# A change to a kernel

A Trainium2 kernel in raw Bass. Each change is traced through the code before it is run; then its result is given, and at the end why.

## The inputs

From the reference program:

~~~python
D_MODEL = 1024
BATCH = 1
SEQ = 256
DEPTH = 2
D_FF = 2816
NORM_EPS = 1e-6
N_BRANCH = 4
GDN_HEADS = 4
GDN_DK = 64
GDN_DV = 64
GDN_CONV = 4
GDN_CHUNK = 64
S5_GROUPS = 16
S5_GROUP_WIDTH = 16
S5_STATE = 64
S5_WIDTH = S5_GROUPS * S5_GROUP_WIDTH
LRU_WIDTH = 256
LRU_BLOCKS = 4
LRU_BLOCK_WIDTH = LRU_WIDTH // LRU_BLOCKS
LRU_CONV = 4
LRU_C = 8.0
RET_HEADS = 4
RET_DK = 64
RET_DV = 64
RET_CHUNK = 128
ROPE_BASE = 10000.0
BRANCH_WIDTH = 256
IN_SPLITS = (
    GDN_HEADS * (2 * GDN_DK + GDN_DV),
    GDN_HEADS * GDN_DV,
    GDN_HEADS,
    GDN_HEADS,
    S5_WIDTH,
    LRU_WIDTH,
    LRU_WIDTH,
    RET_HEADS * RET_DK,
    RET_HEADS * RET_DK,
    RET_HEADS * RET_DV,
    RET_HEADS * RET_DV,
    N_BRANCH * D_MODEL,
)
N_IN = sum(IN_SPLITS)
kernel_name = "hybrid_gdn_s5_rglru_retnet_macaron"
F32 = jnp.float32
~~~

The reference program's inputs, by name, type and shape:

~~~text
x: float32 [1, 256, 1024]
positions: int32 [1, 256]
ffn1_norm: float32 [2, 1024]
ffn1_w_gate: float32 [2, 1024, 2816]
ffn1_w_up: float32 [2, 1024, 2816]
ffn1_w_down: float32 [2, 2816, 1024]
mix_norm: float32 [2, 1024]
w_in: float32 [2, 1024, 6920]
gdn_conv_w: float32 [2, 4, 768]
gdn_a_log: float32 [2, 4]
gdn_dt_bias: float32 [2, 4]
gdn_norm_w: float32 [2, 64]
s5_lambda_re: float32 [2, 16, 64]
s5_lambda_im: float32 [2, 16, 64]
s5_b_re: float32 [2, 16, 64, 16]
s5_b_im: float32 [2, 16, 64, 16]
s5_c_re: float32 [2, 16, 16, 64]
s5_c_im: float32 [2, 16, 16, 64]
s5_d: float32 [2, 16, 16]
s5_log_dt: float32 [2, 16]
s5_w_glu: float32 [2, 256, 256]
s5_b_glu: float32 [2, 256]
lru_conv_w: float32 [2, 4, 256]
lru_conv_b: float32 [2, 256]
lru_w_a: float32 [2, 4, 64, 64]
lru_b_a: float32 [2, 256]
lru_w_i: float32 [2, 4, 64, 64]
lru_b_i: float32 [2, 256]
lru_lambda: float32 [2, 256]
ret_norm_w: float32 [2, 256]
w_branch: float32 [2, 4, 256, 1024]
w_out: float32 [2, 1024, 1024]
ffn2_norm: float32 [2, 1024]
ffn2_w_gate: float32 [2, 1024, 2816]
ffn2_w_up: float32 [2, 1024, 2816]
ffn2_w_down: float32 [2, 2816, 1024]
final_norm: float32 [1024]
~~~

## The kernel

This version passes the check below. Parts that the changes do not touch are left out, as marked.

~~~python
import math
import numpy as np
import concourse.bass as bass
from concourse import mybir
from contextlib import ExitStack
F32 = mybir.dt.float32
F32R = mybir.dt.float32r
ALU = mybir.AluOpType
ACT = mybir.ActivationFunctionType
P = 128
SEQ, DM, DFF, DEPTH = 256, 1024, 2816, 2
KD = DM // P
# ... lines 13 to 16 left out
NST = 8
# ... lines 18 to 22 left out
GELU_C = math.sqrt(2.0 / math.pi)
# ... lines 24 to 31 left out
for _name, _n in [("n1", 8), ("nm", 8), ("n2", 8), ("gconv", 24), ("dtb", 1), ("alog", 1), ("gnorm", 1),
                  ("lre", 8), ("lim", 8), ("ldt", 8), ("s5d", 2), ("bglu", 2), ("lconv", 8), ("lcb", 2),
                  ("lba", 2), ("lbi", 2), ("lam", 2), ("rnorm", 2), ("sbr", 256), ("sbi", 256),
                  ("scr", 256), ("sci", 256), ("wglu", 512), ("wa", 256), ("wi", 256)]:
# ... lines 36 to 40 left out
for _name, _n in [("ident", 128), ("one", 1), ("bo", 128), ("incl", 128), ("lev", 128 * LEVELS), ("perm", 128),
                  ("rmask", 4 * 256),
                  ("freq", 1), ("fnorm", 8)]:
# ... lines 44 to 46 left out
PROJ = ["ba", "qkv0", "qkv1", "qkv2", "lx", "ly", "su", "z", "rq", "rk", "rg", "rv"]
SLAB = 53152
DOWN_K = [(0, 8), (8, 15), (15, 22)]
def _pieces():
    out = []
    def pair(name):
        out.extend([(f"{name}.0", 8, None), (f"{name}.1", 8, name)])
    def ffn(f):
        for m in range(MF):
            pair(f"gu{f}_{m}")
        for j in range(4):
            for o in range(2):
                for n, (a, b) in enumerate(DOWN_K):
                    out.append((f"dn{f}_{j}.{3 * o + n}", b - a, f"dn{f}_{j}" if (o, n) == (1, 2) else None))
    ffn(1)
    for name in PROJ:
        if name == "ba":
            out.append(("ba.0", 8, "ba"))
        else:
            pair(name)
    for i in range(16):
# ... lines 68 to 74 stand in the diff
PIECES = _pieces()
PIECE_INDEX = {name: i for i, (name, _, _) in enumerate(PIECES)}
UNIT_PIECES = {}
for _i, (_name, _, _) in enumerate(PIECES):
    UNIT_PIECES.setdefault(_name.split(".")[0], []).append(_i)
UNIT_ORDER = list(UNIT_PIECES)
PIECE_AT = {}
_at = 0
for _name, _n, _ in PIECES:
    PIECE_AT[_name] = _at
# ... lines 85 to 91 stand in the diff
        + [(f"mg{m}{ab}", "dve") for m in range(KD) for ab in "ab"] + [(f"wo{i}", "dve") for i in range(4)]
        + [("ssq2", "act")] + [(f"gu2_{m}", "dve") for m in range(MF)] + [(f"dn2_{j}", "dve") for j in range(4)])
LEVEL_UNITS = [()] + [("xt", "ty")] * (LEVELS - 2) + [("ty",)]
SIDE = ([("lr", "act"), ("li", "act"), ("l2q", "act"), ("l2k", "act"), ("rowt", "act"), ("ktr", "dve"), ("vtr", "dve"),
         ("eb", "act")]
        + [(n, "dve") for n in ("gb0", "gb1", "kk0", "bb0", "kk1", "bb1", "qk0", "qk1")]
# ... lines 98 to 110 stand in the diff
        self.index = {name: i for i, (name, _) in enumerate(order)}
    def bank(self, name):
        return self.banks[self.index[name] % len(self.banks)]
    def ready(self, name):
        return self.index[name] + 1
    def previous(self, name):
        i = self.index[name] - len(self.banks)
        return self.order[i] if i >= 0 else None
    def taken(self, name):
        i = self.index[name]
        return sum(1 for _, e in self.order[:i + 1] if e == self.order[i][1])
def trunk(nc, weights, params, consts, positions, x_in, y_out):
    ctx = ExitStack()
    with ctx:
# ... lines 125 to 138 left out
        xh, xl = two("xh", KD, dt=F32R), two("xl", KD, dt=F32R)
# ... lines 140 to 146 left out
        griffin = wide[:, 30:32, :]
# ... lines 148 to 151 left out
        zz, su, ly = two("zz"), two("su"), two("ly")
        lxp = two("lxp", 2, SEQ + 3)
        ret = two("ret", 8)
        rq, rk, rg, rv = (ret[:, 2 * i:2 * i + 2, :] for i in range(4))
# ... lines 156 to 170 left out
        tmpA, tmpB, tmpC, tmpD, tmpE, tmpF = (two("tmp" + c) for c in "ABCDEF")
# ... lines 172 to 174 left out
        ropec, ropes = two("ropec", 1)[:, 0, :], two("ropes", 1)[:, 0, :]
# ... lines 176 to 181 left out
        psum = [ctx.enter_context(nc.psum_tensor(f"bank{i}", [P, 512], F32)) for i in range(8)]
        main = Units(MAIN, psum[0:4])
        side = Units(SIDE, psum[4:7])
        ybank = psum[7]
# ... lines 186 to 188 left out
        def S(name):
            if name not in per_layer:
                per_layer[name] = nc.alloc_semaphore(name)
            return per_layer[name]
        def par_(name, a=0, b=None):
            lo, hi = PCOLS[name]
            return par[:, lo + a:(lo + b if b is not None else hi)]
        def cst_(name, a=0, b=None):
            lo, hi = CCOLS[name]
            return cst[:, lo + a:(lo + b if b is not None else hi)]
        def halves(ap, n=2):
            return ap.rearrange("p (k t) -> p k t", k=n)
        def over(ap, n):
            return ap.unsqueeze(1).to_broadcast([P, n, ap.shape[-1]])
        ident, bo = cst_("ident"), cst_("bo")
# ... lines 204 to 212 left out
        hba, hbi, hbg = small[:, 156:158], small[:, 158:160], small[:, 160:162]
# ... lines 214 to 226 left out
        with nc.Block() as block:
# ... lines 228 to 241 left out
                def link(ins):
                    n[0] += 1
                    ins.then_inc(once["pre_dve"], 1)
                    dve.wait_ge(once["pre_dve"], n[0])
# ... lines 246 to 258 left out
            def _(act):
                act.wait_ge(once["pre_dve"], 2 + 2 * 7)
                nc.scalar.activation(ropes, tmpC[:, 0, :], ACT.Sin)
                nc.scalar.activation(ropec, tmpC[:, 1, :], ACT.Sin).then_inc(once["pre_act"], 1)
        with nc.Fori(0, DEPTH) as layer:
            with nc.Block() as block:
                @block.sync
                def _(sp):
                    sp.dma_start(par[:], params[bass.ds(layer, 1), :, :].rearrange("a p n -> (a p) n")).then_inc(S("par"), 16)
                    for i, (name, n, _) in enumerate(PIECES):
# ... lines 269 to 271 left out
                        src = weights[bass.ds(layer, 1), at:at + P * P * n].rearrange("a (p n) -> (a p) n", p=P)
                        sp.dma_start(slot(raw, i), src).then_inc(S(f"raw{i % RAW_SLOTS}"), 16)
                @block.tensor
                def _(pe):
                    mm = nc.tensor.matmul
                    def piece(name):
                        i = PIECE_INDEX[name]
                        pe.wait_ge(*low_ready(i))
                        return [slot(ring, i).rearrange("p (k m) -> p k m", m=P) for ring in (whi, wlo)]
                    def product(out, w, a, start, stop):
                        mm(out, w[0], a[0], start=start, stop=False)
                        mm(out, w[0], a[1], start=False, stop=False)
                        return mm(out, w[1], a[0], start=False, stop=stop)
                    def main_bank(name):
                        if main.previous(name):
                            who = main.previous(name)
                            pe.wait_ge(S(f"main_{who[1]}"), main.taken(who[0]))
                        return main.bank(name)
                    def side_bank(name):
                        if side.previous(name):
                            who = side.previous(name)
                            pe.wait_ge(S(f"side_{who[1]}"), side.taken(who[0]))
                        return side.bank(name)
                    def ssq(unit, which):
                        ps = main_bank(unit)
                        for k in range(KD):
                            if k % 2 == 0:
# ... lines 299 to 321 stand in the diff
                            for o in range(2):
                                for n, (k0, k1) in enumerate(DOWN_K):
                                    wh, wl = piece(f"{unit}.{3 * o + n}")
                                    for m in range(k0, k1):
                                        if j == 0 and o == 0:
                                            pe.wait_ge(S("hidden"), MF * (f - 1) + m + 1)
                                        last = product(ps[:, o * SEQ:(o + 1) * SEQ], (wh[:, m - k0, :], wl[:, m - k0, :]),
                                                       (hh[:, m, :], hl[:, m, :]), m == 0, m == MF - 1)
                                    if (o, n) != (1, 2):
                                        last.then_inc(S("part"), 1)
                            last.then_inc(S("main"), 1)
# ... lines 333 to 339 stand in the diff
                    for o in range(2):
                        wh, wl = piece(f"rv.{o}")
                        for j in range(2):
                            c, q = slice(j * P, (j + 1) * P), j * SEQ + o * P
                            for k in range(KD):
                                last = product(ps[:, q:q + P], (xh[:, k, c], xl[:, k, c]), (wh[:, k, :], wl[:, k, :]), k == 0, k == KD - 1)
                        last.then_inc(S("main" if o else "part"), 1)
                    def gate(i):
                        pair(f"g{i}")
# ... lines 349 to 357 left out
                    for unit, q0, ev in (("l2q", 0, 1), ("l2k", 2, 2)):
                        pe.wait_ge(S("qk_sq"), ev)
# ... lines 360 to 413 left out
                    def s5_out(s):
# ... lines 415 to 419 left out
                        mm(o, par_("sci", s * 32, s * 32 + 32), xs[:, 1, :], start=False, stop=True, tile_position=(0, q)).then_inc(S("s5y"), 1)
                    pe.wait_ge(S("main_act"), main.taken("su"))
                    for lv in range(LEVELS):
                        for hp in range(2):
# ... lines 424 to 427 left out
                            if lv == 1:
                                pe.wait_ge(S("side_act"), side.taken(f"t{hp}_0"))
                            if lv > 1:
                                pe.wait_ge(S("side_dve"), side.taken(f"xt{hp}_{lv - 1}"))
# ... lines 432 to 440 left out
                        for hp in range(2):
                            if lv:
                                pe.wait_ge(S("side_act"), side.taken(f"t{hp}_{lv}"))
                            if lv > 1:
                                pe.wait_ge(S("side_dve"), side.taken(f"ty{hp}_{lv - 1}"))
                            for n in LEVEL_UNITS[lv]:
                                ps = side_bank(f"{n}{hp}_{lv}")
                                for i in range(4):
                                    t, j = i // 2, i % 2
                                    a, b = (my, mt) if n == "xt" else (mt, my)
                                    last = mm(ps[:, i * P:(i + 1) * P], a[:, hp, t, j, :], b[:, hp, t, j, :], start=True, stop=True)
                                last.then_inc(S("side"), 1)
                        if lv < 4:
                            s5_in(2 * lv)
                            s5_in(2 * lv + 1)
# ... lines 456 to 467 stand in the diff
                        t, hp = h // 2, h % 2
                        for j in range(2):
                            o = j * 256 + h * DH
                            last = mm(ps[:, o:o + DH], my[:, hp, t, j, :], vb[:, j, h * DH:(h + 1) * DH], start=True, stop=True)
                    last.then_inc(S("side"), 1)
                    ps = side_bank("w")
                    for h in range(NH):
                        t, hp = h // 2, h % 2
                        for j in range(2):
                            o = t * SEQ + j * P
                            last = mm(ps[64 * hp:64 * hp + 64, o:o + P], kbe[:, j, h * DH:(h + 1) * DH], my[:, hp, t, j, :], start=True, stop=True)
                    last.then_inc(S("side"), 1)
                    def state_up(n):
                        j, r = n // 2, slice(64 * (n % 2), 64 * (n % 2) + 64)
                        if n == 0:
                            pe.wait_ge(S("side_act"), side.taken("u"))
                        else:
                            pe.wait_ge(S("side_dve"), side.taken(f"ws{n}"))
# ... lines 486 to 489 left out
                    def from_state(n):
                        r0 = 64 * (n % 2)
                        c = slice(64 * n, 64 * n + 64)
                        pe.wait_ge(S("side_dve"), side.taken(f"su{n - 1}"))
                        pe.wait_ge(S("side_act"), side.taken("w"))
                        ps = side_bank(f"ws{n}")
                        for t in range(2):
                            last = mm(ps[r0:r0 + 64, t * P:(t + 1) * P], wT[:, t, c], state[:, t, :], start=True, stop=True)
                        last.then_inc(S("side"), 1)
                        ps = side_bank(f"oi{n}")
                        for t in range(2):
                            last = mm(ps[:, t * 64:(t + 1) * 64], state[:, t, :], qdec[:, t, c], start=True, stop=True)
                        last.then_inc(S("side"), 1)
                    def scores(h):
                        t, r = h // 2, slice(64 * (h % 2), 64 * (h % 2) + 64)
# ... lines 505 to 521 stand in the diff
                    ps = side_bank("ro")
                    for h in range(NH):
                        t, q = h // 2, 64 * (h % 2)
                        v = slice(h * DH, (h + 1) * DH)
# ... lines 526 to 539 stand in the diff
                        for h in range(NH):
# ... lines 541 to 559 stand in the diff
                        wh, wl = piece(f"mg{m}.0")
                        for ab in range(2):
                            ps = main_bank(f"mg{m}{'ab'[ab]}")
                            for n2 in range(2):
                                n = 2 * ab + n2
                                for k in range(2):
# ... lines 566 to 573 stand in the diff
                def _(act):
                    A = nc.scalar.activation
                    chain = [0]
                    def link(ins):
                        chain[0] += 1
                        ins.then_inc(S("act"), 1)
                        act.wait_ge(S("act"), chain[0])
                    split = [0]
                    def split_to(n):
                        for i in range(split[0], min(n, len(PIECES))):
# ... lines 584 to 588 left out
                    def ahead(unit):
                        split_to(UNIT_PIECES[unit][-1] + 3)
                    def square(which, j):
                        if which:
                            act.wait_ge(S("main_dve"), main.taken((f"dn1_{j}", f"wo{j}")[which - 1]))
                        A(squared[:, 2 * j:2 * j + 2, :], x[:, 2 * j:2 * j + 2, :], ACT.Square).then_inc(S("squares"), 1)
                    def high_inputs(which):
                        for k in range(KD):
                            act.wait_ge(S("xf"), which * KD + k + 1)
                            A(xh[:, k, :], flat8[:, k, :], ACT.Copy).then_inc(S("xh"), 1)
                    def high_merged():
                        for k in range(KD):
                            split_to(UNIT_PIECES[f"mg{k}"][-1] + 4)
                            act.wait_ge(S("summed"), k + 1)
                            A(xh[:, k, :], ret[:, k, :], ACT.Copy).then_inc(S("sum_high"), 1)
                    def rms(unit, which):
                        act.wait_ge(S("main"), main.ready(unit))
                        A(tmpA[:, 0, :], main.bank(unit)[:, 0:SEQ], ACT.Sqrt, bias=eps_col, scale=1.0 / DM).then_inc(S("main_act"), 1)
                        high_inputs(which)
                    def high_hidden(f, m):
                        act.wait_ge(S("main_dve"), main.taken(f"gu{f}_{m}"))
                        A(hh[:, m, :], tmpC[:, m % 2, :], ACT.Copy).then_inc(S("hh"), 1)
                    def silus(f, ms):
                        for m in ms:
                            ahead(f"gu{f}_{m}")
                            act.wait_ge(S("main"), main.ready(f"gu{f}_{m}"))
# ... lines 615 to 678 left out
                    A(mx_sq[:, 0:2, :], qkv[:, 0:2, :], ACT.Square, scale=0.5).then_inc(S("qk_sq"), 1)
                    A(mx_sq[:, 2:4, :], qkv[:, 2:4, :], ACT.Square, scale=0.5).then_inc(S("qk_sq"), 1)
                    def gate(i):
                        ahead(f"g{i}")
                        act.wait_ge(S("main"), main.ready(f"g{i}"))
                        if i == 11:
                            act.wait_ge(S("s5x"), 8)
                        if i == 15:
                            act.wait_ge(S("branch2"), 1)
                        A(gates[:, 2 * i:2 * i + 2, :], halves(main.bank(f"g{i}")[:]), ACT.Tanh, scale=0.5).then_inc(S("main_act"), 1)
                    for unit, dst, hb in (("lr", tmpB, hba), ("li", tmpD, hbi)):
                        act.wait_ge(S("side"), side.ready(unit))
                        A(dst[:, 0, :], side.bank(unit)[:, 0:SEQ], ACT.Tanh, scale=0.5, bias=hb[:, 0:1])
                        A(dst[:, 1, :], side.bank(unit)[:, SEQ:512], ACT.Tanh, scale=0.5, bias=hb[:, 1:2]).then_inc(S("side_act"), 1)
                    act.wait_ge(S("log_a"), 1)
                    A(tmpF, tmpC, ACT.Exp, scale=2.0)
                    A(tmpE, tmpC, ACT.Tanh, scale=-1.0).then_inc(S("lru_t"), 1)
                    act.wait_ge(S("lru_t"), 1)
                    A(tmpC, tmpC, ACT.Exp).then_inc(S("lru_a"), 1)
                    gate(0)
                    for unit, dst in (("l2q", mx_sq[:, 0:2, :]), ("l2k", mx_sq[:, 2:4, :])):
                        act.wait_ge(S("side"), side.ready(unit))
                        A(dst, halves(side.bank(unit)[:]), ACT.Sqrt, scale=float(DH), bias=eps_col).then_inc(S("side_act"), 1)
                    act.wait_ge(S("lru_q"), 1)
                    A(tmpE, tmpE, ACT.Sqrt, scale=0.25).then_inc(S("lru_m"), 1)
                    gate(1)
                    act.wait_ge(S("side"), side.ready("rowt"))
                    A(rowT, halves(side.bank("rowt")[:, 0:SEQ]), ACT.Identity).then_inc(S("side_act"), 1)
                    act.wait_ge(S("gelu_in"), 1)
                    A(tmpD, tmpD, ACT.Tanh, scale=GELU_C).then_inc(S("gelu_t"), 1)
                    act.wait_ge(S("side"), side.ready("eb"))
                    A(egb, halves(side.bank("eb")[:]), ACT.Exp).then_inc(S("side_act"), 1)
                    gate(2)
                    for hp in range(2):
                        act.wait_ge(S("side_dve"), side.taken(f"gb{hp}"))
                        A(flat(dec)[:, hp, :], flat(dec)[:, hp, :], ACT.Exp).then_inc(S("dec"), 1)
                    gate(3)
                    gate(4)
                    for lv in range(LEVELS):
                        for hp in range(2):
# ... lines 719 to 724 stand in the diff
                    A(wT, halves(side.bank("w")[:]), ACT.Identity).then_inc(S("side_act"), 1)
                    gate(11)
# ... lines 727 to 756 stand in the diff
                        square(2, i)
                    rms("ssq2", 2)
                    silus(2, range(MF))
                    for j in range(4):
                        ahead(f"dn2_{j}")
                @block.gpsimd
                def _(pool):
                    tt = nc.gpsimd.tensor_tensor
                    def low_parts(names):
                        for i in [i for i in BY_POOL if PIECES[i][0].split(".")[0] in names]:
                            pool.wait_ge(S("high"), i + 1)
                            tt(slot(wlo, i), slot(raw, i), r32(slot(whi, i)), ALU.subtract).then_inc(S("low_pool"), 1)
                    def level_blocks(lv):
                        for hp in range(2):
                            if lv == 0:
                                pool.wait_ge(S("side_dve"), side.taken(f"qk{hp}"))
                            elif lv == 1:
                                pool.wait_ge(S("y_first"), hp + 1)
                            else:
                                pool.wait_ge(S("side"), side.ready(f"t{hp}_{lv - 1}"))
                            tt(lowc[:, hp].rearrange("p t j c -> p (t j) c"), low[:, hp].rearrange("p t j c -> p (t j) c"),
                               over(cst_("lev", lv * P, (lv + 1) * P), 4), ALU.mult).then_inc(S("lowc"), 1)
                    def s5_back(s):
                        ss, xs = (tmpC, tmpD)[s % 2], (tmpE, tmpF)[s % 2]
                        pool.wait_ge(S("s5s"), s + 1)
                        if s >= 1:
                            pool.wait_ge(S("s5x"), s)
                        if s >= 2:
                            pool.wait_ge(S("s5y"), s - 1)
                        tt(xs, ss, over(cosE[:, s, :], 2), ALU.mult)
                        tt(s5n, ss, over(sinE[:, s, :], 2), ALU.mult).then_inc(S("pool"), 1)
# ... lines 788 to 793 left out
                    def link(ins):
                        chain[0] += 1
                        ins.then_inc(S("turn_step"), 1)
                        pool.wait_ge(S("turn_step"), chain[0])
                    pool.wait_ge(S("normed"), KD)
# ... lines 799 to 814 left out
                    for hp in range(2):
                        pool.wait_ge(S("lowc"), hp + 1)
                        tt(my[:, hp].rearrange("p t j c -> p (t j) c"), over(ident, 4), lowc[:, hp].rearrange("p t j c -> p (t j) c"),
                           ALU.subtract).then_inc(S("y_first"), 1)
                    for lv in range(LEVELS):
                        if lv + 1 < LEVELS:
                            level_blocks(lv + 1)
                        if lv + 2 == LEVELS:
                            pool.wait_ge(S("lowc"), 2 * LEVELS)
                            nc.gpsimd.memset(state, 0.0).then_inc(S("state_zero"), 1)
# ... lines 825 to 830 stand in the diff
                        pool.wait_ge(S("sum_high"), m + 1)
                        tt(xl[:, m, :], ret[:, m, :], r32(xh[:, m, :]), ALU.subtract).then_inc(S("merged"), 1)
                @block.vector
                def _(dve):
                    V = nc.vector
                    chain = [0]
                    def link(ins):
                        chain[0] += 1
                        ins.then_inc(S("dve"), 1)
                        dve.wait_ge(S("dve"), chain[0])
                    split = [0]
# ... lines 842 to 846 left out
                    def ahead(unit):
                        split_to(UNIT_PIECES[unit][-1] + 3)
                    def low_input(which, k):
                        dve.wait_ge(S("xh"), which * KD + k + 1)
                        V.tensor_tensor(xl[:, k, :], flat8[:, k, :], r32(xh[:, k, :]), ALU.subtract).then_inc(S("normed"), 1)
                    def normed(unit, which, wname):
                        dve.wait_ge(S("main_act"), main.taken(unit))
                        link(V.reciprocal(tmpA[:, 1, :], tmpA[:, 0, :]))
                        for k in range(KD):
                            V.scalar_tensor_tensor(flat8[:, k, :], x[:, k, :], par_(wname, k, k + 1), tmpA[:, 1, :], ALU.mult, ALU.mult).then_inc(S("xf"), 1)
# ... lines 857 to 859 left out
                    def low_hidden(f, m):
                        dve.wait_ge(S("hh"), MF * (f - 1) + m + 1)
                        V.tensor_tensor(hl[:, m, :], tmpC[:, m % 2, :], r32(hh[:, m, :]), ALU.subtract).then_inc(S("hidden"), 1)
                    def up(f, ms):
                        for m in ms:
# ... lines 865 to 869 left out
                            V.tensor_tensor(tmpC[:, m % 2, :], tmpB[:, m % 2, :], ps[:, SEQ:512], ALU.mult).then_inc(S("main_dve"), 1)
# ... lines 871 to 1053 left out
                    def branch(n, src):
                        link(V.tensor_copy(brh[:, n], src))
                        V.tensor_tensor(brl[n], src, r32(brh[:, n]), ALU.subtract).then_inc(S(f"branch{n}"), 1)
# ... lines 1057 to 1059 left out
                    for hp in range(2):
# ... lines 1061 to 1067 left out
                        last.then_inc(S("side_dve"), 1)
                    tj = lambda m, hp: m[:, hp].rearrange("p t j c -> p (t j) c")
                    for hp in range(2):
                        dve.wait_ge(S("dec"), hp + 1)
                        link(V.tensor_tensor(tj(dec, hp), tj(dec, hp), over(cst_("incl"), 4), ALU.mult))
                        dve.wait_ge(S("side"), side.ready(f"kk{hp}"))
                        V.tensor_tensor(flat(low)[:, hp, :], side.bank(f"kk{hp}")[:], flat(dec)[:, hp, :], ALU.mult).then_inc(S("side_dve"), 1)
                        dve.wait_ge(S("side_dve"), side.taken(f"kk{hp}"))
                        dve.wait_ge(S("side"), side.ready(f"bb{hp}"))
                        V.tensor_tensor(flat(low)[:, hp, :], side.bank(f"bb{hp}")[:], flat(low)[:, hp, :], ALU.mult).then_inc(S("side_dve"), 1)
                    ahead("g3")
                    for hp in range(2):
                        dve.wait_ge(S("side"), side.ready(f"qk{hp}"))
                        V.tensor_tensor(flat(attn)[:, hp, :], side.bank(f"qk{hp}")[:], flat(dec)[:, hp, :], ALU.mult).then_inc(S("side_dve"), 1)
                    def s5_state(s):
                        ps = halves(side.bank(f"pq{s}")[:])
                        dve.wait_ge(S("side"), side.ready(f"pq{s}"))
                        if s:
                            dve.wait_ge(S("s5s"), s)
                        V.tensor_tensor(tmpA, ps, over(cosE[:, s, :], 2), ALU.mult)
                        V.tensor_tensor(tmpB, ps, over(sinE[:, s, :], 2), ALU.mult).then_inc(S("side_dve"), 1)
                        dve.wait_ge(S("side_dve"), side.taken(f"pq{s}"))
# ... lines 1090 to 1096 left out
                        V.tensor_tensor_scan(ss[:, 1, :], mag, tmpA[:, 1, :], 0.0, ALU.mult, ALU.add).then_inc(S("s5s"), 1)
                    dve.wait_ge(S("tables"), 2)
                    ahead("g4")
                    for lv in range(LEVELS):
                        ahead(f"g{5 + lv}")
                        for hp in range(2):
                            for n in LEVEL_UNITS[lv]:
                                m = mx if n == "xt" else my
                                unit = f"{n}{hp}_{lv}"
                                dve.wait_ge(S("side"), side.ready(unit))
                                V.tensor_tensor(flat(m)[:, hp, :], flat(m)[:, hp, :], side.bank(unit)[:], ALU.subtract).then_inc(S("side_dve"), 1)
# ... lines 1108 to 1122 stand in the diff
                        for t in range(2):
                            for hp in range(2):
                                r, c = slice(64 * hp, 64 * hp + 64), slice(64 * hp, 64 * hp + 64)
                                pc = slice(t * P + 64 * hp, t * P + 64 * hp + 64)
# ... lines 1127 to 1133 left out
                        last.then_inc(S("side_dve"), 1)
                    def values(n):
                        r, j = slice(64 * (n % 2), 64 * (n % 2) + 64), n // 2
                        dve.wait_ge(S("side"), side.ready(f"ws{n}"))
                        V.tensor_tensor(uu[r, j, :], uu[r, j, :], side.bank(f"ws{n}")[r, 0:256], ALU.subtract).then_inc(S("side_dve"), 1)
                    def masked(h):
                        dve.wait_ge(S("side"), side.ready(f"sc{h}"))
                        mask = cst_("rmask", SEQ * h, SEQ * (h + 1))
                        V.tensor_tensor(scm[:, h, 0:SEQ], side.bank(f"sc{h}")[:, 0:SEQ], mask, ALU.mult)
                        V.tensor_tensor(scm[:, h, SEQ:384], side.bank(f"sc{h}")[:, SEQ:384], mask[:, 0:P], ALU.mult).then_inc(S("side_dve"), 1)
                    ahead("g11")
# ... lines 1145 to 1173 stand in the diff
                        ps = halves(side.bank(f"oa{j}")[:, 0:256])
                        if j == 0:
                            V.tensor_copy(go[:, :, 0:64], ps[:, :, 0:64])
# ... lines 1177 to 1184 stand in the diff
                    link(last)
# ... lines 1186 to 1200 stand in the diff
                        a, b = ((tmpA, tmpB), (tmpC, tmpD))[m % 2]
                        dve.wait_ge(S("main_dve"), main.taken(f"mg{m}b"))
                        link(V.tensor_tensor(a, a, b, ALU.add))
                        V.tensor_tensor(ret[:, m, :], a[:, 0, :], a[:, 1, :], ALU.add).then_inc(S("summed"), 1)
                    for m in range(KD):
                        ahead(f"mg{m}")
                        pair_ab = ((tmpA, tmpB), (tmpC, tmpD))[m % 2]
                        if m >= 2:
                            dve.wait_ge(S("summed"), m - 1)
                        for ab, t in enumerate(pair_ab):
                            unit = f"mg{m}{'ab'[ab]}"
                            dve.wait_ge(S("main"), main.ready(unit))
                            V.scalar_tensor_tensor(t, gbr[:, 2 * ab:2 * ab + 2, m, :], 1.0, halves(main.bank(unit)[:]), ALU.add, ALU.mult).then_inc(S("main_dve"), 1)
# ... lines 1214 to 1223 left out
        with nc.Block() as block:
            @block.scalar
            def _(act):
                nc.scalar.activation(flat8, x, ACT.Square).then_inc(once["fin_act"], 1)
                act.wait_ge(once["fin_pe"], 1)
                nc.scalar.activation(tmpA[:, 0, :], psum[0][:, 0:SEQ], ACT.Sqrt, bias=eps_col, scale=1.0 / DM).then_inc(once["fin_act"], 1)
# ... lines 1230 to 1236 left out
            def _(dve):
                dve.wait_ge(once["fin_act"], 2)
                nc.vector.reciprocal(tmpA[:, 1, :], tmpA[:, 0, :]).then_inc(once["fin_dve"], 1)
# ... lines 1240 to 1248 left out
def _weight_stream(a, l):
    def tiles(w):
# ... lines 1251 to 1253 left out
    def pair(name, w):
        for o in range(w.shape[1]):
            out[f"{name}.{o}"] = w[:, o]
# ... lines 1257 to 1267 left out
    ba = np.zeros((DM, P), np.float32)
# ... lines 1269 to 1271 left out
    pair("ba", tiles(ba))
# ... lines 1273 to 1279 left out
    wo = tiles(a["w_out"][l])
# ... lines 1281 to 1328 left out
def _constants(fnorm):
# ... lines 1330 to 1343 left out
    perm = np.zeros((P, P))
# ... lines 1345 to 1378 left out
~~~

## The check

Each version is built for the chip and then run in the instruction-level simulator with its race detector on. The run must end, and the outputs must be finite and agree with the reference within bounds. A version can fail by a data race, a semaphore race, a deadlock, NaN or inf, wrong values, a read of memory that it has not written, or a refusal by the build. The simulator fills memory that was never written with NaN and refuses most reads of bytes that still belong to an earlier tile.

## Change 1, to the kernel above

~~~diff
--- before.py
+++ after.py
@@ -68,7 +68,8 @@
         pair(f"g{i}")
     for m in range(KD):
         out.append((f"mg{m}.0", 8, f"mg{m}b"))
-    for i in range(4):
+    out.extend((f"wo{i}.{o}", 8, f"wo{i}" if o else None) for o in range(2) for i in range(2))
+    for i in range(2, 4):
         pair(f"wo{i}")
     ffn(2)
     return out
@@ -85,7 +86,8 @@
     _at += P * P * _n
 LAYER_FLOATS = _at
 BY_POOL = [i for i, (_n, _, _) in enumerate(PIECES)
-           if _n.startswith("mg") or (_n.split(".")[0] in PROJ[1:] + ["g0", "g1", "g2", "g3"] and _n.endswith(".1"))]
+           if _n.startswith("mg") or (_n.split(".")[0] in PROJ[1:] + ["g0", "g1", "g2", "g3"] and _n.endswith(".1"))
+           or _n in [f"g{_k}.1" for _k in range(11, 16)]]
 BY_DVE = [i for i in range(len(PIECES)) if i not in BY_POOL]
 MAIN = ([("ssq1", "act")] + [(f"gu1_{m}", "dve") for m in range(MF)] + [(f"dn1_{j}", "dve") for j in range(4)]
         + [("ssqm", "act")] + [(n, "act") for n in PROJ] + [(f"g{i}", "act") for i in range(16)]
@@ -98,13 +100,14 @@
         + [u for lv in range(LEVELS) for u in
            ([(f"t0_{lv}", "act"), (f"t1_{lv}", "act")]
             + [(f"{n}{hp}_{lv}", "dve") for hp in range(2) for n in LEVEL_UNITS[lv]]
-            + [(f"pq{s}", "dve") for s in ([2 * lv, 2 * lv + 1] if lv < 4 else [])])]
-        + [("rotq", "dve"), ("rotk", "dve"), ("u", "act"), ("w", "act"),
+            + [(f"pq{s}", "dve") for s in ([2 * lv, 2 * lv + 1] if lv < 4 else [])]
+            + ([("rotq", "dve"), ("rotk", "dve")] if lv == 4 else []))]
+        + [("u", "act"), ("w", "act"),
            ("su0", "dve"), ("sc0", "dve"), ("sc1", "dve"),
            ("ws1", "dve"), ("oi1", "act"), ("su1", "dve"), ("sc2", "dve"), ("sc3", "dve"),
            ("ws2", "dve"), ("oi2", "act"), ("su2", "dve"), ("ro", "act"),
-           ("ws3", "dve"), ("oi3", "act"), ("rm", "dve"), ("oa0", "dve"), ("oa1", "dve"),
-           ("rv2", "act"), ("gs", "act"), ("glu", "act")])
+           ("ws3", "dve"), ("oi3", "act"), ("glu", "act"), ("rm", "dve"),
+           ("oa0", "dve"), ("oa1", "dve"), ("rv2", "act"), ("gs", "act")])
 class Units:
     def __init__(self, order, banks):
         self.order, self.banks = order, banks
@@ -299,23 +302,21 @@
                                 pe.wait_ge(S("squares"), which * 4 + k // 2 + 1)
                             last = mm(ps[:, 0:SEQ], ones, squared[:, k, :], start=(k == 0), stop=(k == KD - 1))
                         last.then_inc(S("main"), 1)
-                    def pair(unit, normed=None, merged=False):
-                        ps = main_bank(unit)
+                    def half(unit, o, arrival=None):
+                        ps = main_bank(unit) if o == 0 else main.bank(unit)
+                        wh, wl = piece(f"{unit}.{o}")
+                        for k in range(KD):
+                            if arrival is not None and o == 0:
+                                pe.wait_ge(S(arrival[0]), arrival[1] + k + 1)
+                            last = product(ps[:, o * SEQ:(o + 1) * SEQ], (wh[:, k, :], wl[:, k, :]), (xh[:, k, :], xl[:, k, :]),
+                                           k == 0, k == KD - 1)
+                        last.then_inc(S("main" if PIECES[PIECE_INDEX[f"{unit}.{o}"]][2] else "part"), 1)
+                    def pair(unit, arrival=None):
                         for o in range(len(UNIT_PIECES[unit])):
-                            wh, wl = piece(f"{unit}.{o}")
-                            for k in range(KD):
-                                if normed is not None and o == 0:
-                                    pe.wait_ge(S("normed"), normed * KD + k + 1)
-                                if merged and o == 0:
-                                    pe.wait_ge(S("merged"), k + 1)
-                                last = product(ps[:, o * SEQ:(o + 1) * SEQ], (wh[:, k, :], wl[:, k, :]), (xh[:, k, :], xl[:, k, :]),
-                                               k == 0, k == KD - 1)
-                            if o == 0 and unit != "ba":
-                                last.then_inc(S("part"), 1)
-                        last.then_inc(S("main"), 1)
+                            half(unit, o, arrival)
                     def ffn(f, which):
                         for m in range(MF):
-                            pair(f"gu{f}_{m}", which if m == 0 else None)
+                            pair(f"gu{f}_{m}", ("normed", which * KD) if m == 0 else None)
                         for j in range(4):
                             unit = f"dn{f}_{j}"
                             ps = main_bank(unit)
@@ -333,7 +334,7 @@
                     ssq("ssq1", 0)
                     ffn(1, 0)
                     ssq("ssqm", 1)
-                    pair("ba", normed=1)
+                    pair("ba", ("normed", KD))
                     for unit in PROJ[1:11]:
                         pair(unit)
                     ps = main_bank("rv")
@@ -456,12 +457,13 @@
                         if 0 < lv < 5:
                             s5_out(2 * lv - 2)
                             s5_out(2 * lv - 1)
-                    pe.wait_ge(S("main_act"), main.taken("rv"))
-                    for unit, src in (("rotq", rq), ("rotk", rk)):
-                        ps = side_bank(unit)
-                        for t in range(2):
-                            last = mm(ps[:, t * SEQ:(t + 1) * SEQ], cst_("perm"), src[:, t, :], start=True, stop=True)
-                        last.then_inc(S("side"), 1)
+                        if lv == 4:
+                            pe.wait_ge(S("main_act"), main.taken("rv"))
+                            for unit, src in (("rotq", rq), ("rotk", rk)):
+                                ps = side_bank(unit)
+                                for t in range(2):
+                                    last = mm(ps[:, t * SEQ:(t + 1) * SEQ], cst_("perm"), src[:, t, :], start=True, stop=True)
+                                last.then_inc(S("side"), 1)
                     pe.wait_ge(S("side_dve"), side.taken(f"ty1_{LEVELS - 1}"))
                     ps = side_bank("u")
                     for h in range(NH):
@@ -505,17 +507,22 @@
                         ps = side_bank(f"sc{h}")
                         mm(ps[:, 0:SEQ], rk[r, t, 0:P], rq[r, t, :], start=True, stop=True)
                         mm(ps[:, SEQ:384], rk[r, t, P:SEQ], rq[r, t, P:SEQ], start=True, stop=True).then_inc(S("side"), 1)
-                    gate(11)
+                    def means(unit, src):
+                        ps = side_bank(unit)
+                        for t in range(2):
+                            last = mm(ps[:, t * SEQ:(t + 1) * SEQ], bo, src[:, t, :], start=True, stop=True)
+                        last.then_inc(S("side"), 1)
+                    half("g11", 0)
                     state_up(0)
                     pe.wait_ge(S("rotated"), 2)
                     scores(0)
                     scores(1)
-                    gate(12)
+                    half("g11", 1)
                     from_state(1)
                     state_up(1)
                     scores(2)
                     scores(3)
-                    gate(13)
+                    half("g12", 0)
                     from_state(2)
                     state_up(2)
                     pe.wait_ge(S("side_dve"), side.taken("sc3"))
@@ -526,14 +533,18 @@
                         mm(ps[q:q + 64, t * SEQ:(t + 1) * SEQ], rv[:, 0, v], scm[:, h, 0:SEQ], start=True, stop=False)
                         last = mm(ps[q:q + 64, t * SEQ + P:(t + 1) * SEQ], rv[:, 1, v], scm[:, h, SEQ:384], start=False, stop=True)
                     last.then_inc(S("side"), 1)
-                    gate(14)
+                    half("g12", 1)
                     from_state(3)
+                    pe.wait_ge(S("s5g"), 1)
+                    ps = side_bank("glu")
+                    for o in range(2):
+                        for k in range(2):
+                            c = k * 256 + o * P
+                            last = mm(ps[:, o * SEQ:(o + 1) * SEQ], par_("wglu", c, c + P), tmpE[:, k, :], start=(k == 0), stop=(k == 1))
+                    last.then_inc(S("side"), 1)
                     pe.wait_ge(S("side_act"), side.taken("ro"))
-                    ps = side_bank("rm")
-                    for t in range(2):
-                        last = mm(ps[:, t * SEQ:(t + 1) * SEQ], bo, tmpB[:, t, :], start=True, stop=True)
-                    last.then_inc(S("side"), 1)
-                    gate(15)
+                    means("rm", tmpB)
+                    half("g13", 0)
                     pe.wait_ge(S("side_dve"), side.taken("ws3"))
                     for j in range(2):
                         ps = side_bank(f"oa{j}")
@@ -541,19 +552,13 @@
                             t, q = h // 2, 64 * (h % 2)
                             last = mm(ps[q:q + 64, t * P:(t + 1) * P], uu[:, j, h * DH:(h + 1) * DH], attn[:, h % 2, t, j, :], start=True, stop=True)
                         last.then_inc(S("side"), 1)
-                    for unit, ev, src in (("rv2", "ro_sq", tmpC), ("gs", "go_sq", tmpD)):
-                        pe.wait_ge(S(ev), 1)
-                        ps = side_bank(unit)
-                        for t in range(2):
-                            last = mm(ps[:, t * SEQ:(t + 1) * SEQ], bo, src[:, t, :], start=True, stop=True)
-                        last.then_inc(S("side"), 1)
-                    pe.wait_ge(S("s5g"), 1)
-                    ps = side_bank("glu")
-                    for o in range(2):
-                        for k in range(2):
-                            c = k * 256 + o * P
-                            last = mm(ps[:, o * SEQ:(o + 1) * SEQ], par_("wglu", c, c + P), tmpE[:, k, :], start=(k == 0), stop=(k == 1))
-                    last.then_inc(S("side"), 1)
+                    pe.wait_ge(S("ro_sq"), 1)
+                    means("rv2", tmpC)
+                    half("g13", 1)
+                    pe.wait_ge(S("go_sq"), 1)
+                    means("gs", tmpD)
+                    gate(14)
+                    gate(15)
                     for b in range(NB):
                         pe.wait_ge(S(f"branch{b}"), 1)
                     for m in range(KD):
@@ -566,8 +571,21 @@
                                     last = product(ps[:, n2 * SEQ:(n2 + 1) * SEQ], (wh[:, 2 * n + k, :], wl[:, 2 * n + k, :]),
                                                    (brh[:, n, k, :], brl[n][:, k, :]), k == 0, k == 1)
                             last.then_inc(S("main"), 1)
-                    for i in range(4):
-                        pair(f"wo{i}", merged=i == 0)
+                    banks = [main_bank("wo0"), main_bank("wo1")]
+                    tiles = [piece("wo0.0"), piece("wo1.0")]
+                    for i, ks in ((0, range(KD - 1)), (1, range(KD - 1)), (0, [KD - 1]), (1, [KD - 1])):
+                        wh, wl = tiles[i]
+                        for k in ks:
+                            if i == 0:
+                                pe.wait_ge(S("merged"), k + 1)
+                            last = product(banks[i][:, 0:SEQ], (wh[:, k, :], wl[:, k, :]), (xh[:, k, :], xl[:, k, :]),
+                                           k == 0, k == KD - 1)
+                        if k == KD - 1:
+                            last.then_inc(S("part"), 1)
+                    half("wo0", 1)
+                    half("wo1", 1)
+                    for i in range(2, 4):
+                        pair(f"wo{i}")
                     ssq("ssq2", 2)
                     ffn(2, 2)
                 @block.scalar
@@ -719,6 +737,8 @@
                             act.wait_ge(S("side"), side.ready(f"t{hp}_{lv}"))
                             A(flat(mt if lv else mx)[:, hp, :], side.bank(f"t{hp}_{lv}")[:], ACT.Identity).then_inc(S("side_act"), 1)
                         gate(5 + lv)
+                    act.wait_ge(S("s5gin"), 1)
+                    A(tmpE, tmpE, ACT.Tanh, scale=GELU_C).then_inc(S("s5gt"), 1)
                     act.wait_ge(S("side"), side.ready("u"))
                     A(uu, halves(side.bank("u")[:]), ACT.Identity).then_inc(S("side_act"), 1)
                     act.wait_ge(S("side"), side.ready("w"))
@@ -727,30 +747,31 @@
                     def inter(n):
                         act.wait_ge(S("side"), side.ready(f"oi{n}"))
                         A(go[:, :, 64 * n:64 * n + 64], halves(side.bank(f"oi{n}")[:, 0:P]), ACT.Identity).then_inc(S("side_act"), 1)
-                    gate(12)
                     inter(1)
+                    ahead("g12")
                     act.wait_ge(S("rotated"), 2)
                     A(tmpA, rg, ACT.Tanh, scale=0.5).then_inc(S("rgt"), 1)
-                    gate(13)
                     inter(2)
                     act.wait_ge(S("side"), side.ready("ro"))
                     A(tmpB, halves(side.bank("ro")[:]), ACT.Identity).then_inc(S("side_act"), 1)
-                    gate(14)
+                    gate(12)
                     inter(3)
+                    ahead("g13")
+                    act.wait_ge(S("side"), side.ready("glu"))
+                    A(tmpF[:, 0, :], side.bank("glu")[:, 0:SEQ], ACT.Tanh, scale=0.25, bias=hbg[:, 0:1])
+                    A(tmpF[:, 1, :], side.bank("glu")[:, SEQ:512], ACT.Tanh, scale=0.25, bias=hbg[:, 1:2]).then_inc(S("side_act"), 1)
                     act.wait_ge(S("side_dve"), side.taken("rm"))
                     A(tmpC, tmpB, ACT.Square).then_inc(S("ro_sq"), 1)
-                    gate(15)
                     act.wait_ge(S("side_dve"), side.taken("oa1"))
                     A(tmpD, go, ACT.Square).then_inc(S("go_sq"), 1)
                     act.wait_ge(S("side"), side.ready("rv2"))
                     A(tmpC, halves(side.bank("rv2")[:]), ACT.Sqrt, bias=eps_col).then_inc(S("side_act"), 1)
+                    gate(13)
+                    ahead("g14")
                     act.wait_ge(S("side"), side.ready("gs"))
                     A(tmpD, halves(side.bank("gs")[:]), ACT.Sqrt, bias=eps_col).then_inc(S("side_act"), 1)
-                    act.wait_ge(S("s5gin"), 1)
-                    A(tmpE, tmpE, ACT.Tanh, scale=GELU_C).then_inc(S("s5gt"), 1)
-                    act.wait_ge(S("side"), side.ready("glu"))
-                    A(tmpF[:, 0, :], side.bank("glu")[:, 0:SEQ], ACT.Tanh, scale=0.25, bias=hbg[:, 0:1])
-                    A(tmpF[:, 1, :], side.bank("glu")[:, SEQ:512], ACT.Tanh, scale=0.25, bias=hbg[:, 1:2]).then_inc(S("side_act"), 1)
+                    gate(14)
+                    gate(15)
                     high_merged()
                     for i in range(4):
                         ahead(f"wo{i}")
@@ -825,6 +846,7 @@
                         if lv < 4:
                             s5_back(2 * lv)
                             s5_back(2 * lv + 1)
+                    low_parts([f"g{i}" for i in range(11, 16)])
                     low_parts(["mg0", "mg1", "mg2"])
                     for m in range(KD):
                         low_parts([f"mg{m + 3}"])
@@ -1108,15 +1130,23 @@
                         if lv < 4:
                             s5_state(2 * lv)
                             s5_state(2 * lv + 1)
-                    dve.wait_ge(S("s5s"), NST)
-                    for i, (unit, src) in enumerate((("rotq", rq), ("rotk", rk))):
-                        dve.wait_ge(S("side"), side.ready(unit))
-                        if i:
-                            dve.wait_ge(S("rotated"), i)
-                        V.tensor_tensor(tmpA, halves(side.bank(unit)[:]), over(ropes, 2), ALU.mult).then_inc(S("side_dve"), 1)
-                        link(V.tensor_tensor(src, src, over(ropec, 2), ALU.mult))
-                        dve.wait_ge(S("side_dve"), side.taken(unit))
-                        V.tensor_tensor(src, src, tmpA, ALU.add).then_inc(S("rotated"), 1)
+                        if lv == 4:
+                            dve.wait_ge(S("s5s"), NST)
+                            for i, (unit, src) in enumerate((("rotq", rq), ("rotk", rk))):
+                                dve.wait_ge(S("side"), side.ready(unit))
+                                if i:
+                                    dve.wait_ge(S("rotated"), i)
+                                V.tensor_tensor(tmpA, halves(side.bank(unit)[:]), over(ropes, 2), ALU.mult).then_inc(S("side_dve"), 1)
+                                link(V.tensor_tensor(src, src, over(ropec, 2), ALU.mult))
+                                dve.wait_ge(S("side_dve"), side.taken(unit))
+                                V.tensor_tensor(src, src, tmpA, ALU.add).then_inc(S("rotated"), 1)
+                    dve.wait_ge(S("s5y"), 8)
+                    for t in range(2):
+                        last = V.scalar_tensor_tensor(su[:, t, :], su[:, t, :], par_("s5d", t, t + 1), ybank[:, t * SEQ:(t + 1) * SEQ], ALU.mult, ALU.add)
+                    link(last)
+                    link(V.tensor_tensor(tmpE, su, su, ALU.mult))
+                    link(V.tensor_scalar(tmpE, tmpE, 0.044715, 1.0, ALU.mult, ALU.add))
+                    V.tensor_tensor(tmpE, tmpE, su, ALU.mult).then_inc(S("s5gin"), 1)
                     def state_up(n):
                         ps = side.bank(f"su{n}")
                         dve.wait_ge(S("side"), side.ready(f"su{n}"))
@@ -1145,29 +1175,22 @@
                     state_up(0)
                     masked(0)
                     masked(1)
-                    ahead("g12")
                     values(1)
                     state_up(1)
                     masked(2)
                     masked(3)
-                    ahead("g13")
+                    dve.wait_ge(S("s5gt"), 1)
+                    V.scalar_tensor_tensor(tmpE, tmpE, 1.0, su, ALU.add, ALU.mult).then_inc(S("s5g"), 1)
+                    ahead("g12")
                     values(2)
                     state_up(2)
-                    branch(2, griffin)
-                    ahead("g14")
-                    values(3)
-                    dve.wait_ge(S("s5y"), 8)
-                    for t in range(2):
-                        last = V.scalar_tensor_tensor(su[:, t, :], su[:, t, :], par_("s5d", t, t + 1), ybank[:, t * SEQ:(t + 1) * SEQ], ALU.mult, ALU.add)
-                    link(last)
-                    link(V.tensor_tensor(tmpE, su, su, ALU.mult))
-                    link(V.tensor_scalar(tmpE, tmpE, 0.044715, 1.0, ALU.mult, ALU.add))
-                    V.tensor_tensor(tmpE, tmpE, su, ALU.mult).then_inc(S("s5gin"), 1)
                     dve.wait_ge(S("rgt"), 1)
                     link(V.scalar_tensor_tensor(rg, tmpA, 1.0, rg, ALU.add, ALU.mult))
+                    values(3)
+                    dve.wait_ge(S("side_act"), side.taken("ro"))
                     dve.wait_ge(S("side"), side.ready("rm"))
                     V.tensor_tensor(tmpB, tmpB, halves(side.bank("rm")[:]), ALU.subtract).then_inc(S("side_dve"), 1)
-                    ahead("g15")
+                    ahead("g13")
                     dve.wait_ge(S("side_act"), side.taken("oi3"))
                     for j in range(2):
                         dve.wait_ge(S("side"), side.ready(f"oa{j}"))
@@ -1177,8 +1200,15 @@
                             V.tensor_tensor(go[:, :, 64:P], go[:, :, 64:P], ps[:, :, 64:P], ALU.add).then_inc(S("side_dve"), 1)
                         else:
                             V.tensor_tensor(go[:, :, P:SEQ], go[:, :, P:SEQ], ps, ALU.add).then_inc(S("side_dve"), 1)
+                    dve.wait_ge(S("side_act"), side.taken("glu"))
+                    dve.wait_ge(S("s5g"), 1)
+                    link(V.scalar_tensor_tensor(tmpF, tmpF, 1.0, tmpE, ALU.add, ALU.mult))
+                    link(V.tensor_scalar(tmpF, tmpF, 0.25, None, ALU.mult))
+                    branch(1, tmpF)
+                    branch(2, griffin)
                     dve.wait_ge(S("side_act"), side.taken("rv2"))
                     link(V.reciprocal(tmpC, tmpC))
+                    ahead("g14")
                     link(V.tensor_tensor(tmpB, tmpB, tmpC, ALU.mult))
                     for t in range(2):
                         last = V.scalar_tensor_tensor(tmpB[:, t, :], tmpB[:, t, :], rnh[:, t:t + 1], rg[:, t, :], ALU.mult, ALU.mult)
@@ -1186,15 +1216,10 @@
                     branch(3, tmpB)
                     dve.wait_ge(S("side_act"), side.taken("gs"))
                     link(V.reciprocal(tmpD, tmpD))
+                    ahead("g15")
                     link(V.tensor_tensor(go, go, tmpD, ALU.mult))
                     link(V.scalar_tensor_tensor(go, go, gnh, zz, ALU.mult, ALU.mult))
                     branch(0, go)
-                    dve.wait_ge(S("s5gt"), 1)
-                    V.scalar_tensor_tensor(tmpE, tmpE, 1.0, su, ALU.add, ALU.mult).then_inc(S("s5g"), 1)
-                    dve.wait_ge(S("side_act"), side.taken("glu"))
-                    link(V.scalar_tensor_tensor(tmpF, tmpF, 1.0, tmpE, ALU.add, ALU.mult))
-                    link(V.tensor_scalar(tmpF, tmpF, 0.25, None, ALU.mult))
-                    branch(1, tmpF)
                     gbr = gates.rearrange("p (n m) t -> p n m t", n=NB)
                     dve.wait_ge(S("main_act"), main.taken("g15"))
                     def merge_sum(m):
~~~

### Trace

1. The diff in order.
 - `_pieces`: wo0/wo1 pieces become wo0.0, wo1.0, wo0.1, wo1.1 (releases None, None, wo0, wo1).
 - `BY_POOL`: g11.1 to g15.1 move from Vector to Pool.
 - `SIDE`: rotq/rotk move into level 4, and glu moves before rm (3 PSUM banks rotate).
 - PE: `half`/`pair(arrival)`; rotation in level 4; gates 11 to 13 cut in halves; glu earlier; `means`; interleaved wo0/wo1 on two main banks.
 - ACT: the s5 tanh (tmpE), glu (tmpF) and gates are reordered.
 - Pool: `low_parts` for g11 to g15 after the level loop.
 - DVE: rotation, the s5 gelu, branches 1 and 2, rg and the `ahead` calls move.

2. Piece accounting. `half` increments main if `PIECES[...][2]` is set, else part. "ba.0" carries "ba", so it goes to main, as the old `unit != "ba"` test did. With a = index of wo0.0, PE issues part for a (i=0, k=7), part for a+1 (i=1, k=7), then main for a+2 and main for a+3. This is the PIECES order, and main increments come as wo0, wo1, the MAIN order. The two release kinds agree with the list.

3. Weight layout. `PIECE_AT` is filled from PIECES, and `_weight_stream` fills `out[f"{name}.{o}"]` by name. Its final packing is left out; nothing printed addresses a wo piece by the old position.

4. wo start. Does waiting for both first pieces before any merge deadlock? `high_merged` at k=7 runs `split_to(a-1+4)`, covering a, a+1, a+2, before its wait on summed 8. DVE's `ahead("mg7")` runs to a-1+3, covering a and a+1, before mg7 is combined. Both low parts therefore exist without waiting on merged. Merged is waited at 1..7 for wo0, then 8; wo1's first seven k use xh/xl already waited for by the same PE stream. Closed.

5. wo banks. Two accumulation groups are open: wo0 and wo1. `main_bank` takes consecutive indices mod 4, so the banks differ; their predecessors are mg6a and mg6b, both evacuated by DVE. The Trainium skill's PSUM page says `first_mm` clears bits over one bank and the written quadrants; so wo1's start leaves wo0's partial sum alone. The second halves start only after both first halves are complete, and cleared bits leave data in place.

6. Later splits: ACT `ahead("wo0")` reaches a+4 before square(2,0). Its slot needs an earlier piece released; the ring depth is left out. For any depth of at least 3 that is a+1 or older, consumed once merged reaches 8, which Pool raises after work ACT and DVE did earlier. No dependence on what follows.

7. Pool order. `BY_POOL` runs g3.1, g11.1, ..., g15.1, mg0, ...; the Pool code calls g11 to g15 and then mg0 to mg2, so `low_pool` counts follow that order. Each read follows `wait_ge(S("high"), i + 1)`. g11.1 is split by ACT at gate(10), whose `ahead` reaches two pieces past g10.1. Pool's level loop needs t4 and s5s, not any gate past 10, so no cycle appears there. The skip in DVE's `split_to` and the body of `low_ready` are left out.

8. Side order on PE. SIDE tail: xt0_4, ty0_4, xt1_4, ty1_4, rotq, rotk, t0_5, t1_5, ty0_5, ty1_5, u, w, su0, sc0, sc1, ws1, oi1, su1, sc2, sc3, ws2, oi2, su2, ro, ws3, oi3, glu, rm, oa0, oa1, rv2, gs. PE's calls come in this order, rotation being last in the level-4 body.

9. Evacuation counts. ACT: t0_5, t1_5, u, w, oi1, oi2, ro, oi3, glu, rv2, gs, equal to the act entries. DVE: ty1_4, rotq, rotk, ty0_5, ty1_5, su0, sc0, sc1, ws1, su1, sc2, sc3, ws2, su2, ws3, rm, oa0, oa1, equal to the dve entries. `taken` numbers hold.

10. Bank reuse, three back: t1_5 after rotq, sc1 after w, sc3 after oi1, ws3 after oi2, glu after ro, rm after ws3, oa0 after oi3, oa1 after glu, rv2 after rm, gs after oa0. Can sc3 stall against ACT? ACT needs main g11, which PE issues before from_state(1); then `inter(1)` frees oi1. ACT's `ahead("g12")` stands after `inter(1)`, so even a shallow ring waiting for g12.0 is served.

11. The rest of that chain. ACT gate(12) needs g12.1, which PE issues before from_state(3); ws3's bank needs oi2, evacuated before gate(12). Then inter(3), `ahead("g13")`, glu. PE glu needs s5g; DVE raises it after masked(3), from s5gt, which ACT issued before u. PE's g13.0 uses the low part from DVE's `ahead("g12")`, whose high part ACT wrote after inter(1). No circle.

12. End of the chain. PE rv2 needs ro_sq, from ACT after rm; g13.1 is Pool's. ACT gate(13) follows rv2, then `ahead("g14")` gives g15 high parts. DVE's `ahead("g14")` follows rv2, needing just that. PE gs needs go_sq, issued before. gate(15) needs branch2, which DVE raises before waiting on rv2. branch0 precedes the wait for main_act g15. All advance.

13. Moved rotation. tmpA was s5_state scratch; `wait_ge(S("s5s"), NST)` and levels 0 to 3 come earlier. DVE overwrites rq/rk only after `side.ready(unit)`, which follows PE's reads. ACT writes tmpA after rotated 2; scores wait for the same.

14. Moved s5 tail. DVE waits s5y 8, reached at PE level 4 (`s5_out(6)`, `s5_out(7)`). That covers PE's reads of tmpE and tmpF and the writes to ybank; su's PE reads precede it in PE order, where the skill says matmuls complete in program order. Does ACT's tmpF write meet an old reader? The chain s5y, s5gin, s5gt, s5g, glu orders it.

15. tmpB, tmpC, tmpD. DVE subtracts into tmpB after `taken("ro")` and rm ready, so PE's read is finished. ACT's Square into tmpC follows gate(11)'s s5x 8, hence Pool is done with it. branch(1) reads tmpF after linked writes; its tmpE was ordered by s5g. Where brh and brl live is left out, so an alias under brl[1] cannot be checked; nothing printed shows one. Gates 12 to 15 are only written later than before.

16. Weighing. No printed line gives a deadlock, unordered access or mismatched count. The riskiest new access is ACT's early tmpF/tmpE use against PE's s5_out reads, closed by `dve.wait_ge(S("s5y"), 8)`; next is the wo interleave, closed by separate banks and the piece release fields. Remaining doubt is in the unseen aliases and ring depth. The forecast is a pass.

Verdict before the run: it passes the check (chance of passing: 85 in 100).

### Result

The version passed the check.

## Why change 1 passed

A near version deadlocked:

~~~text
DeadlockException: Deadlock detected!
simulate(): machine quiescent with 25 timeline(s) still parked — deadlock:
  core 0 I-4800: parked on SemWait { wait: SyncWait { sync_type: semaphore, id: 127, ant_name: Some("side_dve"), wait_mode: sem_ge_imm, wait_value: Some(46), wait_reg: None }, receive_overhead_ns: 12 }
  core 0 I-7834: parked on SemWait { wait: SyncWait { sync_type: semaphore, id: 122, ant_name: Some("side"), wait_mode: sem_ge_imm, wait_value: Some(70), wait_reg: None }, receive_overhead_ns: 8 }
[cut]
~~~

From that version to this one (the hunks that bear on the fault; 3 others are left out):

~~~diff
--- before.py
+++ after.py
@@ -745,4 +749,5 @@
                         A(go[:, :, 64 * n:64 * n + 64], halves(side.bank(f"oi{n}")[:, 0:P]), ACT.Identity).then_inc(S("side_act"), 1)
                     inter(1)
+                    ahead("g12")
                     act.wait_ge(S("rotated"), 2)
                     A(tmpA, rg, ACT.Tanh, scale=0.5).then_inc(S("rgt"), 1)
@@ -752,4 +757,5 @@
                     gate(12)
                     inter(3)
+                    ahead("g13")
                     act.wait_ge(S("side"), side.ready("glu"))
                     A(tmpF[:, 0, :], side.bank("glu")[:, 0:SEQ], ACT.Tanh, scale=0.25, bias=hbg[:, 0:1])
~~~

The easiest break is the split order between ACT and DVE. DVE runs `ahead("g12")` before `values(2)`. It reaches two pieces past g12.1, so it needs the high part of g13.0 (g13.1 is Pool's). ACT's `ahead("g11")`, inside gate(11), stops at g12.1.

In the near version the next ACT split was inside `gate(12)`, after `act.wait_ge(S("side"), side.ready("ro"))`. PE issues "ro" only after `state_up(2)`, which waits for `side.taken("ws2")`, and DVE raises that in `values(2)`, behind its own `ahead("g12")`. That is a closed circle.

The message fits. With LEVELS = 6 (its line is left out), "ro" is the 70th entry of SIDE and "ws2" is its 46th Vector entry, the two parked values `side` 70 and `side_dve` 46. The ids name no engine, so I-4800 is likely PE and I-7834 likely ACT.

The added `ahead("g12")` after `inter(1)` writes g13's high parts before the "ro" wait. `ahead("g13")` breaks a like circle: DVE's `ahead("g13")` stands before "oa1", for which ACT waits ahead of gate(13); that circle alone was not run. The rule comes from the code: each queue runs its waits in order. DVE's `split_to` body is left out; that it waits on `high` is likely, as Pool's printed `low_parts` does.

On a chip. No chip run of this version is shown, and a pass in the simulator leaves that open.

The trace in hindsight. The deciding step is 11: "whose high part ACT wrote after inter(1)". It names the right line, but never traces that DVE's `ahead("g12")` precedes `values(2)`, hence the "ws2" to "ro" circle.

Step 10 holds if "even a shallow ring waiting for g12.0 is served" means a slot that g12.0 must free, since `inter(1)` lets PE reach g12.0; it leaves the reach unsaid: `ahead("g11")` already covers g12.0 and g12.1, and `ahead("g12")` adds g13.0 and g13.1.

Step 12 omits DVE's `ahead("g13")`, which lies on the way to "oa1". Steps 3, 6, 7 and 15 rest partly on left-out lines: the weight packing, the ring depth, `split_to`, `low_ready` and the aliases of `brh` and `brl`. The pass settles these for the simulator.

To carry over. When gates or `ahead` calls move on one engine, list for each `ahead` on the consuming engine the last piece it reaches, and check that the producing engine splits that piece before any wait that depends on what the consumer does next.
